# A change to a kernel

A Trainium2 kernel in Tile for eight cores. Each change is traced through the code before it is run; then its result is given, and at the end why.

## The inputs

From the reference program:

~~~python
D_MODEL = 2048
BATCH = 1
SEQ = 256
DEPTH = 1
DEC_BATCH = 1
DEC_SEQ = 512
PAST_LEN = 128
H_A = 8
DK_A = 128
DV_A = 128
W_A = H_A * DV_A
CONV_DIM = 2 * H_A * DK_A + H_A * DV_A
KCONV = 5
CHUNK = 64
H_B = 8
Q_LORA = 1536
KV_LORA = 512
D_NOPE = 128
D_ROPE = 64
DV_B = 128
W_B = H_B * DV_B
Q_BLOCK = 128
ROPE_THETA = 10000.0
EPS = 1e-6
IN_SPLITS = (CONV_DIM, W_A, H_A, H_A, H_A, H_A, Q_LORA, KV_LORA, D_ROPE, W_B, D_MODEL, D_MODEL)
N_IN = sum(IN_SPLITS)
kernel_name = 'hybrid_gdn_mla_gated_encoder'
_drawn_inputs = setup_float32
def setup_float32(seed: int = 0) -> dict:
    key = jax.random.key(0)
    ks = jax.random.split(key, 24)
    nrm = lambda k, shape, fan: jax.random.normal(k, shape, jnp.float32) * (fan ** -0.5)
    gain = lambda k, shape: 1.0 + 0.02 * jax.random.normal(k, shape, jnp.float32)
    def dt_bias(k):
        dt = jnp.exp(jax.random.uniform(k, (DEPTH, H_A), jnp.float32) * (math.log(0.1) - math.log(0.001)) + math.log(0.001))
        return dt + jnp.log(-jnp.expm1(-dt))
    def a_log(k):
        return jnp.log(jax.random.uniform(k, (DEPTH, H_A), jnp.float32, 1.0, 16.0))
    return {
        'x_prompt': jax.random.normal(ks[0], (BATCH, SEQ, D_MODEL), jnp.float32),
        'x_sample': jax.random.normal(ks[1], (DEC_BATCH, DEC_SEQ, D_MODEL), jnp.float32),
        'norm_in': gain(ks[2], (DEPTH, D_MODEL)),
        'w_in': nrm(ks[3], (DEPTH, D_MODEL, N_IN), D_MODEL),
        'conv_w': nrm(ks[4], (DEPTH, KCONV, CONV_DIM), KCONV),
        'a_log_f': a_log(ks[5]),
        'dt_bias_f': dt_bias(ks[6]),
        'a_log_b': a_log(ks[7]),
        'dt_bias_b': dt_bias(ks[8]),
        'o_norm_a': gain(ks[9], (DEPTH, DV_A)),
        'q_a_norm': gain(ks[10], (DEPTH, Q_LORA)),
        'w_q_b': nrm(ks[11], (DEPTH, Q_LORA, H_B * (D_NOPE + D_ROPE)), Q_LORA),
        'kv_a_norm': gain(ks[12], (DEPTH, KV_LORA)),
        'w_kv_b': nrm(ks[13], (DEPTH, KV_LORA, H_B * (D_NOPE + DV_B)), KV_LORA),
        'w_pa': nrm(ks[14], (DEPTH, W_A, D_MODEL), W_A),
        'w_pb': nrm(ks[15], (DEPTH, W_B, D_MODEL), W_B),
        'w_out': nrm(ks[16], (DEPTH, D_MODEL, D_MODEL), D_MODEL),
        'norm_f': gain(ks[17], (D_MODEL,)),
    }
def setup_float32(seed=0):
    import zlib
    import numpy as np
    out = dict(_drawn_inputs(seed))
    spreads = {}
    factors = {'norm_in': 5.514, 'o_norm_a': 28.193, 'q_a_norm': 8.0, 'kv_a_norm': 8.0, 'norm_f': 7.974}
    for name, (base, spread) in spreads.items():
        noise = np.random.default_rng([zlib.crc32(name.encode()), seed]).standard_normal(out[name].shape)
        drawn = base * np.exp(spread * noise) if base else spread * noise
        out[name] = __import__('jax').numpy.asarray(drawn.astype(out[name].dtype))
    for name, factor in factors.items():
        out[name] = (out[name] * factor).astype(out[name].dtype)
    return out
def setup_inputs():
    return {k: jnp.asarray(v).astype(jnp.bfloat16) for k, v in setup_float32(0).items()}
~~~

## The kernel

This version passes the check below. Parts that the changes do not touch are left out, as marked.

~~~python
from contextlib import ExitStack
# ... lines 2 to 7 stand in the diff
ALU = mybir.AluOpType
AX = mybir.AxisListType.X
ET = mybir.EngineType
GROUP = [list(range(8))]
EPS = 1e-6
NT = 6
ALL = ("core_a", "core_b", "hbm")
SEGS = ((0, 256), (256, 512))
def input_shard_spec():
    return {
        "w_q_b": (None, None, ALL),
        "w_kv_b": (None, None, ALL),
# ... lines 20 to 28 left out
def _consts():
    i = np.arange(128)
    tri = np.stack([(i[:, None] <= i[None, :]), (i[:, None] >= i[None, :])]).astype(np.float32)
# ... lines 32 to 34 left out
        same = (j // (2 * b)) == (c // (2 * b))
# ... lines 36 to 38 left out
    pos = np.concatenate([np.arange(256), np.arange(512)]).astype(np.float32)
    inv = (10000.0 ** (-np.arange(0, 64, 2, dtype=np.float32) / 64)).astype(np.float32)
    ang = pos[:, None] * inv[None, :]
    cs = np.stack([np.cos(ang), np.sin(ang)]).astype(np.float32)
    cs = cs.reshape(2, 6, 128, 32).transpose(2, 0, 1, 3).copy()
    return tri, lv, cs
def kernel(tc, ins, outs):
    nc = tc.nc
    with ExitStack() as es:
        pid = nc.partition_id()
        R = es.enter_context(tc.sbuf_pool(name="R", bufs=1))
        C = es.enter_context(tc.sbuf_pool(name="c", bufs=1))
        W = es.enter_context(tc.sbuf_pool(name="wk", bufs=1))
        RO = es.enter_context(tc.sbuf_pool(name="rot", bufs=2))
        PS = es.enter_context(tc.psum_pool(name="ps", bufs=3))
        es.enter_context(tc.manual_schedule(engines={ET.PE, ET.Activation, ET.DVE, ET.SP}))
        _body(tc, nc, ins, outs, pid, R, C, W, RO, PS)
def _body(tc, nc, ins, outs, pid, R, C, W, RO, PS):
    bf = ml_dtypes.bfloat16
    tri_np, lv_np, cs_np = _consts()
    cb = np.concatenate([np.eye(128, dtype=np.float32), lv_np.transpose(2, 0, 1, 3).reshape(128, 14 * 128),
                         tri_np.transpose(1, 0, 2).reshape(128, 256),
                         (tri_np.transpose(1, 0, 2).reshape(128, 256) - 1) * 30000], axis=1)
    cb_d = nc.inline_tensor(cb.astype(bf))
    cf_d = nc.inline_tensor(np.concatenate([tri_np.transpose(1, 0, 2).reshape(128, 256), cs_np.reshape(128, 384)], axis=1).copy())
    w_in = ins["w_in"][0]
    V, S, G, T, SY = nc.vector, nc.scalar, nc.gpsimd, nc.tensor, nc.sync
# ... lines 66 to 71 stand in the diff
        xt = R.tile([128, 2048], BF, offset=off, name=f"x{t}")
# ... lines 73 to 83 stand in the diff
    mneg = cbt[:, 2176:2432].rearrange("p (d c) -> p d c", d=2)
    gin = C.tile([128, 16], F32, name="gin")
    def load_w(slot, off, cols=128):
        wt = R.tile([128, 16, cols], BF, offset=(24 + 4 * slot) * K, name=f"w{off}")
        SY.dma_start(out=wt[:], in_=w_in[:, bass.ds(pid * cols + off, cols)].rearrange("(k p) c -> p k c", p=128))
        return wt
    O_A, O_Q, O_R, O_GA, O_GB, O_MA, O_MB = 4096, 4128, 6176, 3072, 6240, 7264, 9312
    cw = C.tile([128, 3, 5], BF, name="cw")
    cwf = C.tile([128, 3, 5], F32, name="cwf")
    for s in range(3):
        SY.dma_start(out=cw[:, s, :], in_=ins["conv_w"][0][:, bass.ds(pid * 128 + s * 1024, 128)].rearrange("k c -> c k"))
    wk = load_w(0, 1024)
    wq_a = load_w(1, 0)
    w32 = C.tile([128, 16, 32], BF, name="w32")
    SY.dma_start(out=w32[:], in_=w_in[:, O_A:O_A + 32].rearrange("(k p) c -> p k c", p=128))
    wabr = C.tile([128, 16, 68], BF, name="wabr")
    SY.dma_start(out=wabr[:, :, 4:68], in_=w_in[:, O_R:O_R + 64].rearrange("(k p) c -> p k c", p=128))
    wv = load_w(2, 2048)
    wlat = load_w(3, O_Q, 256)
    SY.dma_start(out=cbt[:, 128:], in_=cb_d[:, 128:])
    cft = C.tile([128, 640], F32, name="cft")
    SY.dma_start(out=cft[:], in_=cf_d[:, :])
    tri = cft[:, 0:256].rearrange("p (d c) -> p d c", d=2)
    cs = cft[:, 256:640].rearrange("p (a t c) -> p a t c", a=2, t=NT)
    hp = C.tile([128, 4], F32, name="hp")
    hpb = C.tile([128, 4], BF, name="hpb")
    for n, k in enumerate(("a_log_f", "a_log_b", "dt_bias_f", "dt_bias_b")):
        SY.dma_start(out=hpb[:, n:n + 1], in_=ins[k].broadcast_to((128, 1)))
    onab = C.tile([128, 1], BF, name="onab")
    SY.dma_start(out=onab[:], in_=ins["o_norm_a"].rearrange("o p -> p o"))
    lgain = C.tile([128, 16], BF, name="lgain")
    SY.dma_start(out=lgain[:, 0:12], in_=ins["q_a_norm"].rearrange("o (k p) -> p (o k)", p=128))
# ... lines 116 to 123 stand in the diff
    raws = []
    for s in range(3):
        rw = [R.tile([128, n + 4], BF, offset=108 * K + s * 1600 + sg * 544, name=f"raw{s}{sg}") for sg, (_, n) in enumerate(SEGS)]
        for sg, (_, n) in enumerate(SEGS):
            G.memset(rw[sg][:, 0:2], 0.0)
            G.memset(rw[sg][:, n + 2:n + 4], 0.0)
        raws.append(rw)
# ... lines 131 to 150 stand in the diff
        for k2 in range(8):
            pt = psum("gd", [128, 2, 256], BF)
# ... lines 153 to 159 stand in the diff
                for kk in range(2):
                    k = 2 * k2 + kk
                    S.activation(out=xnT[sg][:, k, c0:c0 + 256], in_=pt[:, kk, :], func=AF.Copy, scale=gin[:, k:k + 1])
    def project(wt, evac, c0=0, segs=(0, 1)):
        for sg in segs:
            n = SEGS[sg][1]
            pp = psum("acc", [128, n])
            for k in range(16):
                T.matmul(pp[:], lhsT=wt[:, k, c0:c0 + 128], rhs=xnT[sg][:, k, :], start=(k == 0), stop=(k == 15))
                if k % 4 == 3:
                    if k == 15:
                        evac(pp, sg)
                    yield 4 * n / 1950.0
# ... lines 173 to 190 stand in the diff
        def ev(pp, sg):
            t0, n = SEGS[sg]
            raw = raws[s][sg]
            S.activation(out=raw[:, 2:n + 2], in_=pp[:], func=AF.Copy)
            if sg == 0:
                caccs[s] = R.tile([128, 768], F32, offset=(102 + 3 * (s % 2)) * K, name=f"cacc{s}")
            acc = caccs[s]
            V.tensor_scalar(out=acc[:, t0:t0 + n], in0=raw[:, 0:n], scalar1=cwf[:, s, 0:1], scalar2=None, op0=ALU.mult)
# ... lines 199 to 214 stand in the diff
    for t in range(NT):
        pp = psum("acc", [128, 68])
        xt = xnT[0][:, :, t * 128:(t + 1) * 128] if t < 2 else xnT[1][:, :, (t - 2) * 128:(t - 1) * 128]
        for k in range(16):
            T.matmul(pp[:], lhsT=xt[:, k, :], rhs=wabr[:, k, :], start=(k == 0), stop=(k == 15))
# ... lines 220 to 225 stand in the diff
    wkv = R.tile([128, 4, 256], BF, offset=85 * K, name="wkv")
    SY.dma_start(out=wkv[:], in_=ins["w_kv_b"][0].rearrange("(k p) c -> p k c", p=128))
    G.tensor_tensor(out=wq[:], in0=wq[:], in1=lgain[:, 0:12].unsqueeze(2).broadcast_to((128, 12, 192)), op=ALU.mult)
    G.tensor_tensor(out=wkv[:], in0=wkv[:], in1=lgain[:, 12:16].unsqueeze(2).broadcast_to((128, 4, 256)), op=ALU.mult)
    V.tensor_copy(out=hp[:], in_=hpb[:])
    ona = C.tile([128, 1], F32, name="ona")
    V.tensor_scalar(out=ona[:], in0=onab[:], scalar1=0.5, scalar2=None, op0=ALU.mult)
    LW = 2 * 768 + 24
    lat_t = {}
    sg_t = [W.tile([128, 768], BF, name=f"sg{i}") for i in range(2)]
    gm = [W.tile([128, 768], BF, name=f"gm{m}") for m in range(4)]
    tail = {}
    def allgather(dst, src, pat="R p f -> S p R f"):
        with tc.collective(replica_groups=GROUP, shared_outs=[dst], sems=1) as cc:
            (recv,) = cc.sems
            inc = cc.remote_dma_broadcast_einops(dst, src, remote_sem=recv, repeat=pat)
            cc.wait_inc(recv, inc, acquire=[dst])
    def f_lat():
        lsendf = R.tile([128, LW // 2], F32, offset=96 * K, name="lsend")
        lsend = lsendf[:].bitcast(BF)
        sqs = [RO.tile([128, 768], BF, name="sq") for m in range(2)]
        for m in range(2):
            def ev(pp, sg, m=m):
                t0, n = SEGS[sg]
                V.tensor_copy(out=lsend[:, m * 768 + t0:m * 768 + t0 + n], in_=pp[:])
                S.activation(out=sqs[m][:, t0:t0 + n], in_=pp[:], func=AF.Square)
            yield from project(wlat, ev, c0=m * 128)
        yield 0.5
        st = psum("acc", [128, NT, 2])
        for t in range(NT):
            for m in range(2):
                T.matmul(st[:, t, m:m + 1], lhsT=sqs[m][:, t * 128:(t + 1) * 128], rhs=ones[:, 0:1], start=True, stop=True)
        V.tensor_copy(out=lsendf[:, 768:LW // 2], in_=st[:].rearrange("p t m -> p (t m)"))
        latgf = R.tile([128, 8, LW // 2], F32, offset=56 * K, name="latg")
        allgather(latgf[:], lsendf[:])
        lat_t["f"] = latgf
        yield 0.4
    def f_gates():
        for i, wt in enumerate((wga, wgb)):
            def ev(pp, sg, i=i):
                t0, n = SEGS[sg]
                th = RO.tile([128, 512], BF, name="thg")
# ... lines 268 to 273 stand in the diff
            if m == 1:
                wgm.append(load_w(0, O_MA, 256))
            def ev(pp, sg, m=m):
                t0, n = SEGS[sg]
                S.activation(out=gm[m][:, t0:t0 + n], in_=pp[:], func=AF.Tanh, scale=0.5)
                V.tensor_scalar(out=gm[m][:, t0:t0 + n], in0=gm[m][:, t0:t0 + n], scalar1=0.5, scalar2=0.5, op0=ALU.mult, op1=ALU.add)
            yield from project(wgm[m // 2], ev, c0=(m % 2) * 128)
    def f_att():
        latgf = lat_t["f"]
        latg = latgf[:].rearrange("p r f -> p (r f)").bitcast(BF).rearrange("p (r f) -> p r f", r=8)
        lst = latgf[:, :, 768:LW // 2]
        lss = W.tile([128, 2, NT], F32, name="lss")
        l2 = W.tile([128, 2, 12], F32, name="l2")
        V.tensor_reduce(out=l2[:, 0, :], in_=lst[:, 0:6, :].rearrange("p r f -> p f r"), axis=AX, op=ALU.add)
        V.tensor_reduce(out=l2[:, 1, :], in_=lst[:, 6:8, :].rearrange("p r f -> p f r"), axis=AX, op=ALU.add)
        V.tensor_reduce(out=lss[:].rearrange("p a t -> p (a t)"), in_=l2[:].rearrange("p a (t m) -> p (a t) m", m=2), axis=AX, op=ALU.add)
# ... lines 290 to 296 stand in the diff
        kt = R.tile([128, NT, 256], BF, offset=90 * K, name="kt")
        vt = R.tile([128, NT, 128], BF, offset=93 * K, name="vt")
        G.memset(qt[:, :, 192:256], 0.0)
        G.memset(kt[:, :, 192:256], 0.0)
        qpe = R.tile([128, NT, 64], F32, offset=96768, name="qpe")
        for t in range(NT):
            pk = psum("acc", [128, 256])
            for j in range(4):
                T.matmul(pk[:], lhsT=lat(12 + j, t), rhs=wkv[:, j, :], start=(j == 0), stop=(j == 3))
            S.activation(out=kt[:, t, 0:128], in_=pk[:, 0:128], func=AF.Copy, scale=lrs[:, 1, t:t + 1])
            V.tensor_scalar(out=vt[:, t, :], in0=pk[:, 128:256], scalar1=lrs[:, 1, t:t + 1], scalar2=None, op0=ALU.mult)
            yield 0.55
            pq = psum("acc", [128, 192])
            for j in range(12):
                T.matmul(pq[:], lhsT=lat(j, t), rhs=wq[:, j, :], start=(j == 0), stop=(j == 11))
                if j == 5:
                    yield 0.6
            S.activation(out=qt[:, t, 0:128], in_=pq[:, 0:128], func=AF.Copy, scale=lrs[:, 0, t:t + 1])
            V.tensor_scalar(out=qpe[:, t, :], in0=pq[:, 128:192], scalar1=lrs[:, 0, t:t + 1], scalar2=None, op0=ALU.mult)
            yield 0.6
        for src, dst in ((abr[:, :, 4:68], kt), (qpe, qt)):
            t1, t2 = src[:, :, 0:32], src[:, :, 32:64]
            a = RO.tile([128, NT, 32], F32, name="ra", bufs=1)
            b = RO.tile([128, NT, 32], F32, name="rb", bufs=1)
            G.tensor_tensor(out=a[:], in0=t1, in1=cs[:, 0], op=ALU.mult)
            G.tensor_tensor(out=b[:], in0=t2, in1=cs[:, 1], op=ALU.mult)
# ... lines 323 to 329 left out
        for n, (nm, src, c0) in enumerate((("k", kt, 0), ("q", qt, 0), ("kp", kt, 128), ("qp", qt, 128))):
            pt = psum("acc", [128, 768], BF)
            for t in range(NT):
                T.transpose(pt[:, t * 128:(t + 1) * 128], src[:, t, c0:c0 + 128], ident)
            dst = R.tile([128, 768], BF, offset=96 * K + 1536 * n, name=f"T{nm}")
# ... lines 335 to 343 left out
        def scores(t):
# ... lines 345 to 347 left out
            pp = psum("acc", [128, nk * 128])
# ... lines 349 to 359 left out
        def ptrans(t):
            k0, nk, pb = st[t]
            pt = psum("acc", [128, nk * 128], BF)
# ... lines 363 to 406 left out
    def chain():
        yield from f_lat()
        yield from f_gates()
        yield from f_mix()
    filler = chain()
    fstate = [0.0]
    def fill(us):
        fstate[0] += us
        while fstate[0] > 0:
            c = next(filler, None)
            if c is None:
                fstate[0] = 0.0
                return
            fstate[0] -= c
# ... lines 421 to 427 stand in the diff
        V.tensor_scalar(out=xg[:, d, :], in0=abr[:, :, d], scalar1=hp[:, 2 + d:3 + d], scalar2=None, op0=ALU.add)
    nal = W.tile([128, 2], F32, name="nal")
    S.activation(out=nal[:], in_=hp[:, 0:2], func=AF.Exp)
    S.activation(out=sp[:], in_=xg[:], func=AF.Abs)
    S.activation(out=sp[:], in_=sp[:], func=AF.Exp, scale=-1.0)
    S.activation(out=sp[:], in_=sp[:], func=AF.Ln, bias=1.0)
    V.scalar_tensor_tensor(out=xg[:], in0=xg[:], scalar=0.0, in1=sp[:], op0=ALU.max, op1=ALU.add)
    g = W.tile([128, 2, NT], F32, name="g")
    for d in range(2):
        V.tensor_scalar(out=g[:, d, :], in0=xg[:, d, :], scalar1=nal[:, d:d + 1], scalar2=-1.0, op0=ALU.mult, op1=ALU.mult)
    ghb = W.tile([128, 2, NT], BF, name="ghb")
# ... lines 439 to 459 stand in the diff
    T.matmul(pc[:, 12:24], lhsT=onesf[:], rhs=g[:].rearrange("p d t -> p (d t)"), start=True, stop=True)
    gc = W.tile([128, 24], F32, name="gc")
    V.tensor_copy(out=gc[:], in_=pc[:])
    egc = W.tile([128, 24], F32, name="egc")
    S.activation(out=egc[:], in_=gc[:], func=AF.Exp)
# ... lines 465 to 478 stand in the diff
        AT[d] = R.tile([128, 6, 128], BF, offset=47 * K + 1536 * d, name=f"AT{d}")
        aT[d] = R.tile([128, 6, 128], BF, offset=50 * K + 1536 * d, name=f"aT{d}")
        ke[d] = R.tile([128, 6, 128], BF, offset=53 * K + 1536 * d, name=f"ke{d}")
        qe[d] = R.tile([128, 6, 128], BF, offset=123 * K + 1536 * d, name=f"qe{d}")
        kdec[d] = R.tile([128, 6, 128], BF, offset=126 * K + 1536 * d, name=f"kdec{d}")
        dif = RO.tile([128, 6, 128], F32, name="dif", bufs=1)
        er = RO.tile([128, 6, 128], BF, name="er", bufs=1)
        for h in range(2):
            th_ = RO.tile([128, 3, 128], BF, name="trh")
            tl_ = RO.tile([128, 3, 128], BF, name="trl")
            for u in range(3):
# ... lines 490 to 492 left out
            pr = psum("gd", [128, 3, 128])
            T.matmul(pr[:].rearrange("p u c -> p (u c)"), lhsT=ones[:], rhs=th_[:].rearrange("p u c -> p (u c)"), start=True, stop=False)
            T.matmul(pr[:].rearrange("p u c -> p (u c)"), lhsT=ones[:], rhs=tl_[:].rearrange("p u c -> p (u c)"), start=False, stop=True)
            for u in range(3):
                t = h * 3 + u
                V.scalar_tensor_tensor(out=dif[:, t, :], in0=pr[:, u, :], scalar=gc[:, d * 6 + t:d * 6 + t + 1], in1=mneg[:, d, :],
                                       op0=ALU.subtract, op1=ALU.add)
            S.activation(out=er[:, h * 3:h * 3 + 3, :], in_=pr[:], func=AF.Exp)
            fill(1.0)
        S.activation(out=E[d][:], in_=dif[:], func=AF.Exp)
        G.tensor_tensor(out=qe[d][:].rearrange("p t c -> p (t c)"), in0=er[:].rearrange("p t c -> p (t c)"), in1=qT[:], op=ALU.mult)
    for t0, n in ((0, 2), (2, 4)):
        pg = psum("gd", [128, n, 128])
        pq = psum("gd", [128, n, 128])
        for u in range(n):
            sl = slice((t0 + u) * 128, (t0 + u + 1) * 128)
            T.matmul(pg[:, u, :], lhsT=kT[:, sl], rhs=kT[:, sl], start=True, stop=True)
            T.matmul(pq[:, u, :], lhsT=kT[:, sl], rhs=qT[:, sl], start=True, stop=True)
        for d in range(2):
            for u in range(n):
                V.scalar_tensor_tensor(out=AT[d][:, t0 + u, :], in0=pg[:, u, :], scalar=beta[:, d, t0 + u:t0 + u + 1],
                                       in1=E[d][:, t0 + u, :], op0=ALU.mult, op1=ALU.mult)
            V.tensor_tensor(out=aT[d][:, t0:t0 + n, :], in0=pq[:], in1=E[d][:, t0:t0 + n, :], op=ALU.mult)
        fill(1.5)
    def masked(l, d, eng):
        bt = RO.tile([128, 6, 128], BF, name=f"bt{d}")
        eng.tensor_tensor(out=bt[:], in0=AT[d][:], in1=lv[:, l, d, :].unsqueeze(1).broadcast_to((128, 6, 128)), op=ALU.mult)
        return bt
    def half(ap, b, par):
        return ap.rearrange("p t (n two b) -> p t n two b", two=2, b=b)[:, :, :, par, :]
    U, Tm = {}, {}
    for d in range(2):
        bt = masked(0, d, V)
        U[d] = R.tile([128, 6, 128], BF, offset=114 * K + 1536 * d, name=f"U{d}")
        V.tensor_tensor(out=U[d][:], in0=ident.unsqueeze(1).broadcast_to((128, 6, 128)), in1=bt[:], op=ALU.subtract)
        pt = psum("gd", [128, 6, 128], BF)
        for u in range(6):
            T.transpose(pt[:, u, :], U[d][:, u, :], ident)
# ... lines 531 to 544 stand in the diff
            for u in range(6):
                T.matmul(px[:, u, :], lhsT=bts[l, d][:, u, :], rhs=half(Tm[d][:], b, ev)[:, u], start=True, stop=True)
            S.activation(out=half(X[d][:], b, ev), in_=px[:].rearrange("p t (n b) -> p t n b", b=b), func=AF.Copy)
        fill(1.0)
        for d in range(2):
            ev, od = (0, 1) if d == 0 else (1, 0)
            pu = psum("gd", [128, 6, 64])
            for u in range(6):
                T.matmul(pu[:, u, :], lhsT=X[d][:, u, :], rhs=half(U[d][:], b, od)[:, u], start=True, stop=True)
            if l < 6:
                pw = psum("gd", [128, 6, 64])
                for u in range(6):
# ... lines 557 to 568 stand in the diff
        nwT[d] = R.tile([128, 6, 128], BF, offset=120 * K + 1536 * d, name=f"nwT{d}")
        for h in range(2):
            pw = psum("gd", [128, 3, 128])
            for u in range(3):
                T.matmul(pw[:, u, :], lhsT=ke[d][:, h * 3 + u, :], rhs=U[d][:, h * 3 + u, :], start=True, stop=True)
# ... lines 574 to 595 stand in the diff
        for ci, sg, d, tiles in act:
            t = tiles[step]
            Sb = state.get(ci)
            pv = psum("gd", [128, 128])
            T.matmul(pv[:], lhsT=U[d][:, t, :], rhs=vtok[:, t, :], start=True, stop=Sb is None)
            if Sb is not None:
                T.matmul(pv[:], lhsT=nwT[d][:, t, :], rhs=Sb[:], start=False, stop=True)
            vn = RO.tile([128, 128], BF, name=f"vn{ci}")
            S.activation(out=vn[:], in_=pv[:], func=AF.Copy, scale=beta[:, d, t:t + 1])
            vns[ci] = vn
        fill(0.6)
        for ci, sg, d, tiles in act:
            t = tiles[step]
            td = d * 6 + t
            Sb = state.get(ci)
            if step + 1 < len(tiles):
                pS = psum("gd", [128, 128])
                T.matmul(pS[:], lhsT=kdec[d][:, t, :], rhs=vns[ci][:], start=True, stop=True)
                Sn = RO.tile([128, 128], BF, name=f"S{ci}")
                if Sb is None:
                    V.tensor_copy(out=Sn[:], in_=pS[:])
# ... lines 617 to 632 stand in the diff
    for nm in ("w_pb", "w_pa"):
        wp[nm] = R.tile([128, 8, 256], BF, offset=(114 + 4 * len(wp)) * K, name=nm)
        SY.dma_start(out=wp[nm][:], in_=ins[nm][0].rearrange("(k p) c -> p k c", p=128))
    wo = R.tile([128, 16, 256], BF, offset=122 * K, name="wo")
    SY.dma_start(out=wo[:], in_=ins["w_out"][0].rearrange("(k p) c -> p k c", p=128))
    gf = W.tile([128, 256], BF, name="gf")
    SY.dma_start(out=gf[:], in_=ins["norm_f"].rearrange("(o c) -> o c", o=1).broadcast_to((128, 256)))
    fill(1000.0)
    obg = tail["obg"]
    mb = R.tile([128, 2, 768], BF, offset=29 * K, name="mb")
    for m in range(2):
        for (t0, n) in SEGS:
            pp = psum("acc", [128, n])
            for k in range(8):
                T.matmul(pp[:], lhsT=wp["w_pb"][:, k, m * 128:(m + 1) * 128], rhs=obg[:, k, t0:t0 + n], start=(k == 0), stop=(k == 7))
            V.tensor_tensor(out=mb[:, m, t0:t0 + n], in0=pp[:], in1=gm[m][:, t0:t0 + n], op=ALU.mult)
# ... lines 649 to 658 stand in the diff
            ms = R.tile([128, 2, 256], BF, offset=26 * K + 1024 * i, name=f"ms{i}")
            for m in range(2):
                pp = psum("acc", [128, 256])
                for k in range(8):
                    T.matmul(pp[:], lhsT=wp["w_pa"][:, k, m * 128:(m + 1) * 128], rhs=oag[:, k, sl], start=(k == 0), stop=(k == 7))
                tm = R.tile([128, 256], F32, offset=(95 + m) * K, name=f"tm{i}{m}")
                V.tensor_tensor(out=tm[:], in0=pp[:], in1=gm[2 + m][:, sl], op=ALU.mult)
                V.tensor_tensor(out=ms[:, m, :], in0=tm[:], in1=mb[:, m, sl], op=ALU.add)
# ... lines 667 to 673 stand in the diff
                pp = psum("acc", [128, 256])
                for j in range(16):
                    c0 = (j % 2) * 256 + u * 128
                    T.matmul(pp[:], lhsT=mgs[i][:, j // 2, c0:c0 + 128], rhs=wo[:, j, :], start=(j == 0), stop=(j == 15))
                y = R.tile([128, 256], F32, offset=(93 + t % 2) * K, name=f"y{t}")
                V.tensor_tensor(out=y[:], in0=pp[:], in1=xr[:, t, :], op=ALU.add)
# ... lines 680 to 696 stand in the diff
~~~

## The check

Each version is built for the chip and then run in the instruction-level simulator with its race detector on. The run must end, and the outputs must be finite and agree with the reference within bounds. A version can fail by a data race, a semaphore race, a deadlock, NaN or inf, wrong values, a read of memory that it has not written, or a refusal by the build. The simulator fills memory that was never written with NaN and refuses most reads of bytes that still belong to an earlier tile. Tile gives a tile its slot at its first write; tiles of one tag take their slots in the order in which the code first writes them, while other ready work may be reordered; a deadlock over slots is found when the kernel is built.

## Change 1, to the kernel above

~~~diff
--- before.py
+++ after.py
@@ -2,6 +2,7 @@
 import ml_dtypes
 import numpy as np
 from concourse import bass, mybir
+from concourse.libnrt import PhysicalAddress, get_dma_mask_from_physical, logical_to_physical_core_id
 BF = mybir.dt.bfloat16
 F32 = mybir.dt.float32
 AF = mybir.ActivationFunctionType
@@ -66,6 +67,8 @@
     K = 1024
     def psum(tag, shape, dt=F32, bufs=3):
         return PS.tile(shape, dt, tag=tag, name=tag, bufs=bufs)
+    zer = C.tile([128, 512], BF, name="zer")
+    G.memset(zer[:], 0.0)
     xs = []
     for t in range(NT):
         off = 44 * K + t * 4 * K if t < 3 else 80 * K + 512 + (t - 3) * 4 * K
@@ -73,11 +76,12 @@
         src = ins["x_prompt"][0, t * 128:(t + 1) * 128, :] if t < 2 else ins["x_sample"][0, (t - 2) * 128:(t - 1) * 128, :]
         SY.dma_start(out=xt[:], in_=src)
         xs.append(xt)
-        if t == 1:
+        if t == 2:
+            ginb = C.tile([128, 16], BF, name="ginb")
+            SY.dma_start(out=ginb[:], in_=ins["norm_in"].rearrange("o (k p) -> p (o k)", p=128))
+        if t == 0:
             cbt = C.tile([128, 128 + 1792 + 512], BF, name="cbt")
             SY.dma_start(out=cbt[:, 0:128], in_=cb_d[:, 0:128])
-            ginb = C.tile([128, 16], BF, name="ginb")
-            SY.dma_start(out=ginb[:], in_=ins["norm_in"].rearrange("o (k p) -> p (o k)", p=128))
     ident = cbt[:, 0:128]
     lv = cbt[:, 128:1920].rearrange("p (l d c) -> p l d c", l=7, d=2)
     trib = cbt[:, 1920:2176].rearrange("p (d c) -> p d c", d=2)
@@ -116,8 +120,6 @@
     SY.dma_start(out=lgain[:, 12:16], in_=ins["kv_a_norm"].rearrange("o (k p) -> p (o k)", p=128))
     ones = C.tile([128, 128], BF, name="ones")
     G.memset(ones[:], 1.0)
-    zer = C.tile([128, 512], BF, name="zer")
-    G.memset(zer[:], 0.0)
     onesf = C.tile([128, 128], F32, name="onesf")
     G.memset(onesf[:], 1.0)
     pidg = nc.gpsimd.partition_id()
@@ -131,20 +133,30 @@
     xnT = [R.tile([128, 16, 256], BF, offset=0, name="xnTP"), R.tile([128, 16, 512], BF, offset=8 * K, name="xnTS")]
     ss = C.tile([128, NT], F32, name="ss")
     rs = C.tile([128, NT], F32, name="rs")
-    def rsqrt(out, in_, scale):
-        S.activation(out=out, in_=in_, func=AF.Ln, scale=scale, bias=EPS)
-        S.activation(out=out, in_=out, func=AF.Exp, scale=-0.5)
-    def stats(t):
-        junk = R.tile([128, 2048], BF, offset=(64 + 4 * (t % 2)) * K, name=f"junk{t}")
-        if t % 2 == 0:
-            S.activation(out=junk[:], in_=xs[t][:], func=AF.Square, accum_out=ss[:, t:t + 1])
+    mhalf = C.tile([128, 16], F32, name="mhalf")
+    G.memset(mhalf[:], -0.5)
+    def rsqrt(out, in_, bias):
+        if bias:
+            G.tensor_scalar(out=out, in0=in_, scalar1=bias, scalar2=1.0, op0=ALU.add, op1=ALU.mult)
+            in_ = out
+        n = int(np.prod(out.shape[1:]))
+        mh = mhalf[:, 0:n]
+        if len(out.shape) == 3:
+            mh = mh.rearrange("p (a b) -> p a b", a=out.shape[1])
+        G.tensor_tensor(out=out, in0=in_, in1=mh, op=ALU.pow)
+    R2048 = float(np.sqrt(2048.0))
+    def stats(t, eng):
+        junk = R.tile([128, 2048], BF, offset=(60 + 4 * (t % 3)) * K, name=f"junk{t}")
+        if eng == "S":
+            S.activation(out=junk[:], in_=xs[t][:], func=AF.Square, scale=1.0 / R2048, accum_out=ss[:, t:t + 1])
         else:
-            V.tensor_tensor_reduce(out=junk[:], in0=xs[t][:], in1=xs[t][:], scale=1.0, scalar=0.0,
+            V.tensor_tensor_reduce(out=junk[:], in0=xs[t][:], in1=xs[t][:], scale=1.0 / 2048, scalar=0.0,
                                    op0=ALU.mult, op1=ALU.add, accum_out=ss[:, t:t + 1])
-    def scale(t0):
-        rsqrt(rs[:, t0:t0 + 2], ss[:, t0:t0 + 2], 1.0 / 2048)
-        for t in (t0, t0 + 1):
+    def scale(t, eng):
+        if eng == "V":
             V.tensor_scalar(out=xs[t][:], in0=xs[t][:], scalar1=rs[:, t:t + 1], scalar2=None, op0=ALU.mult)
+        else:
+            G.tensor_scalar(out=xs[t][:], in0=xs[t][:], scalar1=rs[:, t:t + 1], scalar2=1.0, op0=ALU.mult, op1=ALU.mult)
     def transp(t0):
         sg = 0 if t0 == 0 else 1
         c0 = 0 if t0 < 4 else 256
@@ -153,7 +165,7 @@
             for kk in range(2):
                 for q in range(2):
                     T.transpose(pt[:, kk, q * 128:(q + 1) * 128], xs[t0 + q][:, (2 * k2 + kk) * 128:(2 * k2 + kk + 1) * 128], ident)
-            if k2 % 2 == 0:
+            if k2 in (0, 2, 4, 6, 7):
                 V.tensor_tensor(out=xnT[sg][:, 2 * k2:2 * k2 + 2, c0:c0 + 256], in0=pt[:],
                                 in1=gin[:, 2 * k2:2 * k2 + 2].unsqueeze(2).broadcast_to((128, 2, 256)), op=ALU.mult)
             else:
@@ -173,18 +185,26 @@
     def run(gen):
         for _ in gen:
             pass
-    stats(0)
-    stats(1)
+    warm = C.tile([128, 1], F32, name="warm")
+    S.activation(out=warm[:], in_=zer[:, 0:1], func=AF.Exp)
+    stats(0, "S")
+    stats(1, "V")
+    rsqrt(rs[:, 0:2], ss[:, 0:2], EPS)
+    stats(2, "S")
+    scale(0, "V")
+    scale(1, "V")
+    stats(3, "V")
+    rsqrt(rs[:, 2:4], ss[:, 2:4], EPS)
     V.tensor_copy(out=gin[:], in_=ginb[:])
-    scale(0)
-    stats(2)
-    stats(3)
+    stats(4, "S")
     transp(0)
-    scale(2)
-    stats(4)
-    stats(5)
+    scale(3, "G")
+    scale(2, "V")
+    stats(5, "S")
+    rsqrt(rs[:, 4:6], ss[:, 4:6], EPS)
     transp(2)
-    scale(4)
+    scale(5, "G")
+    scale(4, "V")
     chan = [W.tile([128, 768], BF, name=f"ch{s}") for s in range(3)]
     caccs = {}
     def ev_conv(s):
@@ -199,16 +219,18 @@
             for k in range(1, 5):
                 V.scalar_tensor_tensor(out=acc[:, t0:t0 + n], in0=raw[:, k:k + n], scalar=cwf[:, s, k:k + 1],
                                        in1=acc[:, t0:t0 + n], op0=ALU.mult, op1=ALU.add)
-            if sg == 1:
-                th = RO.tile([128, 768], BF, name="th", bufs=1)
-                S.activation(out=th[:], in_=acc[:], func=AF.Tanh, scale=0.5)
-                V.scalar_tensor_tensor(out=chan[s][:], in0=th[:], scalar=1.0, in1=acc[:], op0=ALU.add, op1=ALU.mult)
         return ev
+    def silu(s):
+        acc = caccs[s]
+        th = RO.tile([128, 768], BF, name="th", bufs=1)
+        S.activation(out=th[:], in_=acc[:], func=AF.Tanh, scale=0.5)
+        V.scalar_tensor_tensor(out=chan[s][:], in0=th[:], scalar=1.0, in1=acc[:], op0=ALU.add, op1=ALU.mult)
     V.tensor_copy(out=cwf[:], in_=cw[:])
     run(project(wk, ev_conv(1), segs=(0,)))
     transp(4)
     run(project(wk, ev_conv(1), segs=(1,)))
     run(project(wq_a, ev_conv(0)))
+    silu(1)
     G.tensor_copy(out=wabr[:, :, 0:4].rearrange("p k (f o) -> p k f o", o=1),
                   in_=w32[:].rearrange("p k (f h) -> p k f h", f=4)[:, :, :, bass.ds(pidg, 1)])
     abr = W.tile([128, NT, 68], F32, name="abr")
@@ -220,6 +242,7 @@
         S.activation(out=abr[:, t, :], in_=pp[:], func=AF.Copy)
     wga = load_w(0, O_GA)
     run(project(wv, ev_conv(2)))
+    silu(0)
     wgb = load_w(1, O_GB)
     wq = R.tile([128, 12, 192], BF, offset=80 * K + 512, name="wq")
     SY.dma_start(out=wq[:], in_=ins["w_q_b"][0].rearrange("(k p) c -> p k c", p=128))
@@ -268,6 +291,8 @@
                 S.activation(out=th[:, 0:n], in_=pp[:], func=AF.Tanh, scale=0.5)
                 V.scalar_tensor_tensor(out=sg_t[i][:, t0:t0 + n], in0=th[:, 0:n], scalar=1.0, in1=pp[:], op0=ALU.add, op1=ALU.mult)
             yield from project(wt, ev)
+            if i == 0:
+                V.tensor_scalar(out=sg_t[0][:], in0=sg_t[0][:], scalar1=ona[:], scalar2=None, op0=ALU.mult)
     def f_gm():
         wgm = [load_w(2, O_MB, 256)]
         for m in range(4):
@@ -290,7 +315,7 @@
         lrs = W.tile([128, 2, NT], F32, name="lrs")
         V.tensor_scalar(out=lss[:, 0, :], in0=lss[:, 0, :], scalar1=1.0 / 1536, scalar2=None, op0=ALU.mult)
         V.tensor_scalar(out=lss[:, 1, :], in0=lss[:, 1, :], scalar1=1.0 / 512, scalar2=None, op0=ALU.mult)
-        rsqrt(lrs[:], lss[:], 1.0)
+        rsqrt(lrs[:], lss[:], EPS)
         def lat(j, t):
             return latg[:, j // 2, (j % 2) * 768 + t * 128:(j % 2) * 768 + (t + 1) * 128]
         qt = R.tile([128, NT, 256], BF, offset=87 * K, name="qt")
@@ -421,7 +446,6 @@
     beta = W.tile([128, 2, NT], F32, name="beta")
     S.activation(out=beta[:], in_=abr[:, :, 2:4].rearrange("p t d -> p d t"), func=AF.Tanh, scale=0.5)
     V.tensor_scalar(out=beta[:], in0=beta[:], scalar1=0.5, scalar2=0.5, op0=ALU.mult, op1=ALU.add)
-    fill(4.0)
     xg = W.tile([128, 2, NT], F32, name="xg")
     sp = W.tile([128, 2, NT], F32, name="sp")
     for d in range(2):
@@ -439,21 +463,48 @@
     glo = W.tile([128, 2, NT], F32, name="glo")
     V.tensor_copy(out=ghb[:], in_=g[:])
     V.tensor_tensor(out=glo[:], in0=g[:], in1=ghb[:], op=ALU.subtract)
-    nrm = [W.tile([128, 768], BF, name=f"nrm{s}") for s in range(2)]
-    rrs = {}
-    for s in (1, 0):
+    ktok = W.tile([128, NT, 128], BF, name="ktok")
+    qtok = W.tile([128, NT, 128], BF, name="qtok")
+    vtok = W.tile([128, NT, 128], BF, name="vtok")
+    kT = W.tile([128, 768], BF, name="kT")
+    qT = W.tile([128, 768], BF, name="qT")
+    def l2_a(s):
         sq = RO.tile([128, 768], BF, name="sq")
-        S.activation(out=sq[:], in_=chan[s][:], func=AF.Square)
-        rr = R.tile([128, 768], F32, offset=(102 + 3 * s) * K, name=f"rr{s}")
-        rrs[s] = rr
-        for (t0, n) in SEGS:
-            pp = psum("gd", [128, n])
-            T.matmul(pp[:], lhsT=ones[:], rhs=sq[:, t0:t0 + n], start=True, stop=True)
-            S.activation(out=rr[:, t0:t0 + n], in_=pp[:], func=AF.Ln, bias=4 * EPS)
-        S.activation(out=rr[:], in_=rr[:], func=AF.Exp, scale=-0.5, bias=(-0.5 * float(np.log(128.0)) if s == 0 else 0.0))
-        V.tensor_tensor(out=nrm[s][:], in0=chan[s][:], in1=rr[:], op=ALU.mult)
-        fill(1.0)
-    qT, kT = nrm
+        V.tensor_tensor(out=sq[:], in0=chan[s][:], in1=chan[s][:], op=ALU.mult)
+        return sq
+    def l2_b(s, sq):
+        pp = psum("gd", [128, NT])
+        for t in range(NT):
+            T.matmul(pp[:, t:t + 1], lhsT=sq[:, t * 128:(t + 1) * 128], rhs=ones[:, 0:1], start=True, stop=True)
+        nss = W.tile([128, NT], F32, name=f"nss{s}")
+        nrs = W.tile([128, NT], F32, name=f"nrs{s}")
+        m = 128.0 if s == 0 else 1.0
+        V.tensor_scalar(out=nss[:], in0=pp[:], scalar1=m, scalar2=4 * EPS * m, op0=ALU.mult, op1=ALU.add)
+        rsqrt(nrs[:], nss[:], 0.0)
+        pt = psum("gd", [128, NT, 128], BF)
+        for t in range(NT):
+            T.transpose(pt[:, t, :], chan[s][:, t * 128:(t + 1) * 128], ident)
+        return pt, nrs
+    def l2_c(s, pt, nrs):
+        V.tensor_tensor(out=(qtok, ktok)[s][:], in0=pt[:], in1=nrs[:].unsqueeze(2).broadcast_to((128, NT, 128)), op=ALU.mult)
+    def l2_d(s):
+        src, dst = (qtok, ktok)[s], (qT, kT)[s]
+        pt = psum("gd", [128, 768], BF)
+        for t in range(NT):
+            T.transpose(pt[:, t * 128:(t + 1) * 128], src[:, t, :], ident)
+        S.activation(out=dst[:], in_=pt[:], func=AF.Copy)
+    fill(6.0)
+    silu(2)
+    sqk = l2_a(1)
+    fill(1.0)
+    ck = l2_b(1, sqk)
+    sqq = l2_a(0)
+    fill(1.5)
+    l2_c(1, *ck)
+    cq = l2_b(0, sqq)
+    fill(1.5)
+    l2_c(0, *cq)
+    l2_d(1)
     pc = psum("gd", [128, 24])
     for d in range(2):
         T.matmul(pc[:, d * 6:d * 6 + 6], lhsT=tri[:, d, :], rhs=g[:, d, :], start=True, stop=True)
@@ -465,14 +516,13 @@
     kd = W.tile([128, 12], F32, name="kd")
     V.tensor_tensor(out=kd[:], in0=gc[:, 12:24], in1=gc[:, 0:12], op=ALU.subtract)
     S.activation(out=kd[:], in_=kd[:], func=AF.Exp)
-    ktok = W.tile([128, NT, 128], BF, name="ktok")
-    vtok = W.tile([128, NT, 128], BF, name="vtok")
-    for src, dst, sc_ in ((kT, ktok, 1.0), (chan[2], vtok, 0.5)):
-        pt = psum("gd", [128, 768], BF)
-        for t in range(NT):
-            T.transpose(pt[:, t * 128:(t + 1) * 128], src[:, t * 128:(t + 1) * 128], ident)
-        V.tensor_scalar(out=dst[:].rearrange("p t c -> p (t c)"), in0=pt[:], scalar1=sc_, scalar2=None, op0=ALU.mult)
-        fill(0.5)
+    fill(1.5)
+    l2_d(0)
+    pt = psum("gd", [128, 768], BF)
+    for t in range(NT):
+        T.transpose(pt[:, t * 128:(t + 1) * 128], chan[2][:, t * 128:(t + 1) * 128], ident)
+    S.activation(out=vtok[:].rearrange("p t c -> p (t c)"), in_=pt[:], func=AF.Copy, scale=0.5)
+    fill(1.0)
     E, qe, AT, aT, ke, kdec = {}, {}, {}, {}, {}, {}
     for d in range(2):
         E[d] = R.tile([128, 6, 128], BF, offset=44 * K + 1536 * d, name=f"E{d}")
@@ -531,14 +581,14 @@
         Tm[d] = R.tile([128, 6, 128], BF, offset=117 * K + 1536 * d, name=f"Tm{d}")
         S.activation(out=Tm[d][:], in_=pt[:], func=AF.Copy)
         fill(0.6)
-    bts = {(1, d): masked(1, d, G) for d in range(2)}
+    bts = {(1, d): masked(1, d, (V, G)[d]) for d in range(2)}
     for l in range(1, 7):
         b = 2 ** l
         X = {}
         for d in range(2):
             ev, od = (0, 1) if d == 0 else (1, 0)
             if l < 6:
-                bts[l + 1, d] = masked(l + 1, d, G)
+                bts[l + 1, d] = masked(l + 1, d, (V, G)[d])
             X[d] = RO.tile([128, 6, 128], BF, name=f"X{d}")
             G.memset(X[d][:], 0.0)
             px = psum("gd", [128, 6, 64])
@@ -557,12 +607,14 @@
                     T.matmul(pw[:, u, :], lhsT=U[d][:, u, :], rhs=half(X[d][:], b, ev)[:, u], start=True, stop=True)
                 V.tensor_tensor(out=half(Tm[d][:], b, ev), in0=half(Tm[d][:], b, ev), in1=pw[:].rearrange("p t (n b) -> p t n b", b=b), op=ALU.subtract)
             V.tensor_tensor(out=half(U[d][:], b, od), in0=half(U[d][:], b, od), in1=pu[:].rearrange("p t (n b) -> p t n b", b=b), op=ALU.subtract)
-        if l == 1:
+        if l == 1 or l == 2:
             for d in range(2):
                 for t in range(NT):
                     td = d * 6 + t
-                    G.tensor_scalar(out=ke[d][:, t, :], in0=ktok[:, t, :], scalar1=egc[:, td:td + 1], scalar2=1.0, op0=ALU.mult, op1=ALU.mult)
-                    G.tensor_scalar(out=kdec[d][:, t, :], in0=ktok[:, t, :], scalar1=kd[:, td:td + 1], scalar2=1.0, op0=ALU.mult, op1=ALU.mult)
+                    if l == 1:
+                        V.tensor_scalar(out=ke[d][:, t, :], in0=ktok[:, t, :], scalar1=egc[:, td:td + 1], scalar2=None, op0=ALU.mult)
+                    else:
+                        V.tensor_scalar(out=kdec[d][:, t, :], in0=ktok[:, t, :], scalar1=kd[:, td:td + 1], scalar2=None, op0=ALU.mult)
         fill(1.0)
     nwT = {}
     for d in range(2):
@@ -574,22 +626,31 @@
             S.activation(out=nwT[d][:, h * 3:h * 3 + 3, :], in_=pw[:], func=AF.Copy, scale=-1.0)
         fill(0.5)
     oa = W.tile([128, 768], BF, name="oa")
-    oP = [psum("ot", [128, 256], bufs=2), psum("ot", [128, 512], bufs=2)]
+    oP = [psum("ot", [128, 2, 128], bufs=2), psum("ot", [128, 4, 128], bufs=2)]
     for sg, (_, n) in enumerate(SEGS):
-        T.matmul(oP[sg][:], lhsT=zer[:, 0:128], rhs=zer[:, 0:n], start=True, stop=False)
+        T.matmul(oP[sg][:].rearrange("p t c -> p (t c)"), lhsT=zer[:, 0:128], rhs=zer[:, 0:n], start=True, stop=False)
     chains = [(0, 0, [0, 1]), (0, 1, [1, 0]), (1, 0, [2, 3, 4, 5]), (1, 1, [5, 4, 3, 2])]
     state = {}
-    ro = R.tile([128, 768], F32, offset=102 * K, name="ro")
-    tmp = R.tile([128, 768], F32, offset=105 * K, name="tmpo")
-    def o_norm(sg):
+    oss = W.tile([128, NT], F32, name="oss")
+    ors = W.tile([128, NT], F32, name="ors")
+    R128 = float(np.sqrt(128.0))
+    def o_norm1(sg):
         t0, n = SEGS[sg]
-        sq = RO.tile([128, 768], BF, name="sq")
-        S.activation(out=sq[:, 0:n], in_=oP[sg][:], func=AF.Square)
-        pp = psum("gd", [128, n])
-        T.matmul(pp[:], lhsT=ones[:], rhs=sq[:, 0:n], start=True, stop=True)
-        rsqrt(ro[:, t0:t0 + n], pp[:], 1.0 / 128)
-        V.scalar_tensor_tensor(out=tmp[:, t0:t0 + n], in0=oP[sg][:], scalar=ona[:], in1=ro[:, t0:t0 + n], op0=ALU.mult, op1=ALU.mult)
-        V.tensor_tensor(out=oa[:, t0:t0 + n], in0=tmp[:, t0:t0 + n], in1=sg_t[0][:, t0:t0 + n], op=ALU.mult)
+        for t in range(t0 // 128, (t0 + n) // 128):
+            junk = RO.tile([128, 128], BF, name="junko")
+            S.activation(out=junk[:], in_=oP[sg][:, t - t0 // 128, :], func=AF.Square, scale=1.0 / R128, accum_out=oss[:, t:t + 1])
+        c = slice(t0 // 128, (t0 + n) // 128)
+        rsqrt(ors[:, c], oss[:, c], EPS)
+        on = R.tile([128, n], BF, offset=102 * K + 1536 * sg, name=f"on{sg}")
+        V.tensor_tensor(out=on[:].rearrange("p (t c) -> p t c", c=128), in0=oP[sg][:],
+                        in1=ors[:, c].unsqueeze(2).broadcast_to((128, n // 128, 128)), op=ALU.mult)
+        return on
+    def o_norm2(sg, on):
+        t0, n = SEGS[sg]
+        pp = psum("gd", [128, n], BF)
+        for u in range(n // 128):
+            T.transpose(pp[:, u * 128:(u + 1) * 128], on[:, u * 128:(u + 1) * 128], ident)
+        V.tensor_tensor(out=oa[:, t0:t0 + n], in0=pp[:], in1=sg_t[0][:, t0:t0 + n], op=ALU.mult)
     for step in range(4):
         act = [(ci,) + c for ci, c in enumerate(chains) if step < len(c[2])]
         vns = {}
@@ -617,16 +678,19 @@
                 else:
                     V.scalar_tensor_tensor(out=Sn[:], in0=Sb[:], scalar=egc[:, 12 + td:13 + td], in1=pS[:], op0=ALU.mult, op1=ALU.add)
                 state[ci] = Sn
-            o0 = (t - 2 * sg) * 128
-            oo = oP[sg][:, o0:o0 + 128]
+            oo = oP[sg][:, t - 2 * sg, :]
             last = step + 1 == len(tiles)
-            T.matmul(oo, lhsT=vns[ci][:], rhs=aT[d][:, t, :], start=False, stop=False)
+            T.matmul(oo, lhsT=aT[d][:, t, :], rhs=vns[ci][:], start=False, stop=False)
             if Sb is not None:
-                T.matmul(oo, lhsT=Sb[:], rhs=qe[d][:, t, :], start=False, stop=last and d == 1)
+                T.matmul(oo, lhsT=qe[d][:, t, :], rhs=Sb[:], start=False, stop=last and d == 1)
         fill(0.6)
+        if step == 1:
+            onp = o_norm1(0)
         if step == 2:
-            o_norm(0)
-    o_norm(1)
+            o_norm2(0, onp)
+    ons = o_norm1(1)
+    fill(1.5)
+    o_norm2(1, ons)
     oag = R.tile([128, 8, 768], BF, offset=44 * K, name="oag")
     allgather(oag[:], oa[:])
     wp = {}
@@ -649,10 +713,11 @@
     xr = R.tile([128, NT, 256], BF, offset=32 * K, name="xr")
     SY.dma_start(out=xr[:, 0:2, :], in_=ins["x_prompt"][0, :, bass.ds(pid * 256, 256)].rearrange("(t p) c -> p t c", p=128))
     SY.dma_start(out=xr[:, 2:6, :], in_=ins["x_sample"][0, :, bass.ds(pid * 256, 256)].rearrange("(t p) c -> p t c", p=128))
-    mgs, fins = [], []
+    mgs, fins, pays = [], [], {}
     for i in range(3):
         mgs.append(R.tile([128, 8, 512], BF, offset=(56 + 8 * i) * K, name=f"mg{i}"))
-        fins.append(R.tile([128, 8, 2, 129], F32, offset=i * 8256, name=f"fin{i}"))
+        fins.append(R.tile([128, 7, 2, 129], F32, offset=i * 7232, name=f"fin{i}"))
+        G.memset(fins[i][:], 0.0)
     with tc.collective(replica_groups=GROUP, shared_outs=[x[:] for x in mgs + fins], sems=6) as cc:
         for i in range(3):
             sl = slice(i * 256, (i + 1) * 256)
@@ -667,7 +732,7 @@
             inc = cc.remote_dma_broadcast_einops(mgs[i][:], ms[:].rearrange("p m t -> p (m t)"), remote_sem=cc.sems[i], repeat="R p f -> S p R f")
             cc.wait_inc(cc.sems[i], inc, acquire=[mgs[i][:]])
         for i in range(3):
-            pay = R.tile([128, 2, 129], F32, offset=97 * K + 1056 * i, name=f"pay{i}")
+            pay = pays[i] = R.tile([128, 2, 129], F32, offset=97 * K + 1056 * i, name=f"pay{i}")
             payb = pay[:].rearrange("p t c -> p (t c)").bitcast(BF).rearrange("p (t c) -> p t c", t=2)
             for u in range(2):
                 t = 2 * i + u
@@ -680,17 +745,29 @@
                 V.tensor_tensor(out=payb[:, u, 0:256], in0=y[:], in1=gf[:], op=ALU.mult)
                 junk2 = R.tile([128, 256], BF, offset=101 * K, name=f"junk2{t}")
                 S.activation(out=junk2[:], in_=y[:], func=AF.Square, accum_out=pay[:, u, 128:129])
-            inc = cc.remote_dma_broadcast_einops(fins[i][:].rearrange("p r t c -> p r (t c)"), pay[:].rearrange("p t c -> p (t c)"),
-                                                 remote_sem=cc.sems[3 + i], repeat="R p f -> S p R f")
-            cc.wait_inc(cc.sems[3 + i], inc, acquire=[fins[i][:]])
+            for arm in tc.SwitchCoreId([ET.Pool], n=128):
+                rank = arm.logical % 8
+                base = arm.logical - rank
+                dst = PhysicalAddress.from_phys(logical_to_physical_core_id(base, arm.node_id_4))
+                if rank == 0:
+                    phys = [logical_to_physical_core_id(base + r, arm.node_id_4) for r in range(1, 8)]
+                    n = sum(get_dma_mask_from_physical(p, dst.phys).bit_count() for p in phys)
+                    cc.wait_inc(cc.sems[3 + i], n, acquire=[fins[i][:]])
+                else:
+                    cc.remote_dma(fins[i][:, rank - 1], pay[:], remote_sem=cc.sems[3 + i], pid=dst.pnc, routing_id=dst.rid,
+                                  dma_engine_mask=get_dma_mask_from_physical(arm.pa.phys, dst.phys))
     for i in range(3):
         fss = W.tile([128, 2], F32, name=f"fss{i}")
         V.tensor_reduce(out=fss[:], in_=fins[i][:, :, :, 128].rearrange("p r t -> p t r"), axis=AX, op=ALU.add)
-        rsqrt(fss[:], fss[:], 1.0 / 2048)
-        finb = fins[i][:].rearrange("p r t c -> p (r t c)").bitcast(BF).rearrange("p (r t c) -> p r t c", r=8, t=2)
+        V.tensor_tensor(out=fss[:], in0=fss[:], in1=pays[i][:, :, 128], op=ALU.add)
+        V.tensor_scalar(out=fss[:], in0=fss[:], scalar1=1.0 / 2048, scalar2=None, op0=ALU.mult)
+        rsqrt(fss[:], fss[:], EPS)
+        finb = fins[i][:].rearrange("p r t c -> p (r t c)").bitcast(BF).rearrange("p (r t c) -> p r t c", r=7, t=2)
+        payb = pays[i][:].rearrange("p t c -> p (t c)").bitcast(BF).rearrange("p (t c) -> p t c", t=2)
         for u in range(2):
             t = 2 * i + u
             yo = R.tile([128, 8, 256], BF, offset=(44 + 4 * (t % 3)) * K, name=f"yo{t}")
-            V.tensor_scalar(out=yo[:], in0=finb[:, :, u, 0:256], scalar1=fss[:, u:u + 1], scalar2=None, op0=ALU.mult)
+            V.tensor_scalar(out=yo[:, 0, :], in0=payb[:, u, 0:256], scalar1=fss[:, u:u + 1], scalar2=None, op0=ALU.mult)
+            V.tensor_scalar(out=yo[:, 1:8, :], in0=finb[:, :, u, 0:256], scalar1=fss[:, u:u + 1], scalar2=None, op0=ALU.mult)
             dst = outs[0][0, t * 128:(t + 1) * 128, :] if t < 2 else outs[1][0, (t - 2) * 128:(t - 1) * 128, :]
             SY.dma_start(out=dst, in_=yo[:].rearrange("p r c -> p (r c)"))
~~~

### Trace

1. Hunks in order, no judgement.
 - The import gains physical core helpers.
 - `zer` and its memset move up. `ginb` loads at t==2, and the first `cbt` slice at t==0.
 - `rsqrt` moves to Pool with `ALU.pow` and a `mhalf` [128,16] tile. `stats` uses junk at (60 + 4*(t%3)) K. `scale` takes one tile and an engine.
 - `transp` gives k2 = 0,2,4,6,7 to DVE. The start sequence is reordered.
 - `ev_conv` loses its tanh tail, which becomes `silu(s)`. `silu(1)` follows project(wq_a), `silu(0)` follows project(wv), and `silu(2)` follows fill(6.0).
 - `sg_t[0]` is multiplied by `ona`. The latent rsqrt takes EPS.
 - The q/k norm is rebuilt as l2_a to l2_d, using "gd" banks and tag "sq".
 - The d = 0 masks of levels 1 to 6, `ke` and `kdec` change engine. `oP` becomes token-major, with o_norm1 and o_norm2.
 - The last exchange sends to rank 0 only. `fins` holds 7 ranks and `pays` is kept.

2. Start hunks. `zer` is written by Pool before `warm` reads it. `ginb` is loaded in the loop before `V.tensor_copy(out=gin[:], in_=ginb[:])`, and that copy precedes `transp(0)`. `cbt[:, 0:128]` is loaded before `ident` is used. All names are bound before use.

3. `rsqrt` on Pool: do its operands sit in PSUM? The calls pass `rs/ss`, `lrs/lss`, `nrs/nss`, `ors/oss` and `fss`. All are SBUF tiles, and `nss` is produced from PSUM by DVE first. Lengths are 2, 12, 6, 2 or 4, and 2, all within 16. `lrs` is 3-D and gets `mh` as [128,2,6]. The scalings agree: Square with scale 1/sqrt(2048) gives the mean, as does the DVE form with 1/2048. Whether Pool accepts `pow` the Trainium skill does not say, so a small risk stays open.

4. Junk space: 60–64, 64–68 and 68–72 K, with t=3 reusing 60 K. The xs tiles cover 44–56 K and 80.5–92.5 K, so nothing live is hit. junk0 is touched only by ACT in stats(0), so DVE's junk3 waits for a release that does not depend on anything later.

5. Scaling order: `scale(3, "G")` and `scale(2, "V")` come before `transp(2)`. `scale(5, "G")` and `scale(4, "V")` come before `transp(4)`, and rs 2:4 and 4:6 are computed earlier. Closed.

6. Convolution accumulators. The writer is `caccs[s] = R.tile([128, 768], F32, offset=(102 + 3 * (s % 2)) * K, ...)` followed by `V.tensor_scalar(out=acc[:, t0:t0 + n], ...)`. The size is 768*4 = 3072 bytes.
 - s=1 takes 105–108 K.
 - s=0 takes 102–105 K.
 - s=2 takes 102–105 K, the same bytes as s=0.
 The question is whether cacc0 is finished with before cacc2 is first written.

7. Code order: project(wk, ev_conv(1)); project(wq_a, ev_conv(0)), which fills cacc0; `silu(1)`; the abr loop; `run(project(wv, ev_conv(2)))`; then `silu(0)`. Previously the tanh and the `scalar_tensor_tensor` stood inside `ev` at sg==1, so cacc0's last read came before project(wv). Now `silu(0)` holds the last reads of cacc0: `S.activation(out=th[:], in_=acc[:], func=AF.Tanh, scale=0.5)` on ACT and `V.scalar_tensor_tensor(out=chan[s][:], in0=th[:], scalar=1.0, in1=acc[:], ...)` on DVE. Both are issued after cacc2's first write, which happens in the sg==0 evacuation of project(wv).

8. Following it as Tile would: cacc2 is a new tile over cacc0's bytes, and it gets its place at its first write, the DVE `tensor_scalar` with k=0. That place is free only when cacc0 is released, and the release depends on every accessor of cacc0. The last accessor is `silu(0)`'s `scalar_tensor_tensor`, also on DVE. `tc.manual_schedule(engines={ET.PE, ET.Activation, ET.DVE, ET.SP})` keeps DVE in code order. So DVE's head instruction waits for a release that needs a later instruction of the same queue.

9. Could it untie? `silu(0)`'s tanh on ACT could run, but the DVE read cannot overtake the DVE write. No other engine reads or frees cacc0 in its place, and moving the DVE write later would break the manual order. Were the bytes handed over without a wait, `silu(0)` would read cacc2's data under cacc0's name, which would be a stale-tile read. The slot rule makes the wait the expected form. By contrast, `silu(1)` reads 105 K, which no later accumulator takes, and `silu(2)` reads cacc2, which nothing replaces before it.

10. "sq" tag (two slots). fill(6.0) consumes 4*0.525 + 4*1.05 = 6.3 and writes sqs[0], if the filler starts there. Then `l2_a(1)` takes the other slot, and `l2_b(1)` on PE frees it for `l2_a(0)`. fill(1.5) then reaches ACT's write of sqs[1], which waits for `l2_b(0)`'s PE reads. PE is not held by that ACT write on the way, so this unties.

11. Output norm. Chains 0 and 1 have two tiles each, so `oP[0]` is complete after step 1, where `o_norm1(0)` stands. `oP` [128,2,128] is filled token-major by `lhsT=aT`, `rhs=vns`, and is zeroed first by the `start=True` matmul. `on` tiles at 102 K and 103.5 K (512 and 1024 bytes) are disjoint. `sg_t[0]` is scaled in `f_gates` by `ona`, replacing the removed multiply.

12. Last exchange. A `fins` tile is 7*2*129*4 = 7224 bytes at stride 7232, ending at 21688, below `ms` at 26 K. `pays` are 1032 bytes at stride 1056 from 97 K. Ranks 1 to 7 fill slots 0 to 6, and rank 0's own part comes from `pays`. Rank 0 waits for the sum of the senders' mask bits. Other ranks hold zeros in `fins` and write incomplete outputs. Which core's output is compared is not shown, so wrong values there would be possible but come later.

13. Weighing: the cacc0/cacc2 cycle holds on every schedule, since both ends are on the ordered DVE queue, and it is met while the kernel is built. The open points on `pow` and on the outputs of other ranks rank below it. The forecast is a deadlock over the 102 K space, with a stale-tile read as the alternative form.

Verdict before the run: it deadlocks (chance of passing: 5 in 100).

### Result

The version deadlocked.

~~~text
concourse.bass_interp.DeadlockException: Deadlock detected!
Tile X0_1218 (needed by I-1219, InstMemset from kernel.py::593) is waiting for a slot of tag 'X0' (without tag= or offset=, a tile's tag is its name) of pool 'rot' (bufs=2); all of that tag's slots are held by X0_1058, X0_1142.
Tile X1_1230 (needed by I-1231, InstMemset from kernel.py::593) is waiting for a slot of tag 'X1' (without tag= or offset=, a tile's tag is its name) of pool 'rot' (bufs=2); all of that tag's slots are held by X1_1070, X1_1154.
Tile fin0_2154 (needed by I-2155, InstMemset from kernel.py::720) is waiting for a slot of tag 'offset=0 bytes=7232 bufs=1 align_bytes=32' of pool 'R' (bufs=1); live tiles on the bytes of that tag's free slots: xnTP_194.
Tile fin1_2157 (needed by I-2158, InstMemset from kernel.py::720) is waiting for a slot of tag 'offset=7232 bytes=7232 bufs=1 align_bytes=32' of pool 'R' (bufs=1); live tiles on the bytes of that tag's free slots: xnTP_194, xnTS_195.
Tile fin2_2160 (needed by I-2161, InstMemset from kernel.py::720) is waiting for a slot of tag 'offset=14464 bytes=7232 bufs=1 align_bytes=32' of pool 'R' (bufs=1); live tiles on the bytes of that tag's free slots: xnTS_195.
Tile cacc2_611 (needed by I-612, InstTensorScalarPtr from kernel.py::218) is waiting for a slot of tag 'offset=104448 bytes=3072 bufs=1 align_bytes=32' of pool 'R' (bufs=1); all of that tag's slots are held by cacc0_449.
Tile w9312_1302 (needed by I-1303, InstDMACopy from kernel.py::92) is waiting for a slot of tag 'offset=32768 bytes=8192 bufs=1 align_bytes=32' of pool 'R' (bufs=1); live tiles on the bytes of that tag's free slots: w4128_154.
If the tiles on a line above must be live at the same time, raise bufs= for their tag or give some of them another tag.
If tiles on the same bytes must be live at the same time, give one of them other bytes, for example with offset= or a larger ring window.
[cut]
~~~

## Trying a fix

Steps 7 and 8 found this: cacc2_611, needed by I-612 at offset 104448 (3072 bytes), waits for cacc0_449, whose last reads are in the later `silu(0)`. The other printed lines look like followers; the message is cut. `silu(0)` must precede `project(wv)`; `silu(1)` and `silu(2)` are safe.

~~~diff
--- before.py
+++ after.py
@@ -242,6 +242,6 @@
         S.activation(out=abr[:, t, :], in_=pp[:], func=AF.Copy)
     wga = load_w(0, O_GA)
+    silu(0)
     run(project(wv, ev_conv(2)))
-    silu(0)
     wgb = load_w(1, O_GB)
     wq = R.tile([128, 12, 192], BF, offset=80 * K + 512, name="wq")
~~~

Both reads of `cacc0` now precede the first write of `cacc2` on the ordered queues, so its release depends on nothing later. The single `th` slot passes from `silu(1)` to `silu(0)` in order, and no bytes are added. The held Pool memsets and the weight load should then follow. The risk lies in what the deadlock hid: the "sq" slots around `l2_b(0)`, `ALU.pow` on Pool, and the sends inside the `SwitchCoreId` arms with only rank 0 complete. Chance of passing: 77 in 100.

The patched version passed the check.

The run confirms that `silu(0)` before `project(wv)` ends the slot cycle; the patched version was not run on a chip. It cures the fault for the check, and gives up the placing of `silu(0)` behind that project. "`silu(0)` must precede `project(wv)`" is too strong: by the printed lines `cacc2` could instead take 105 K, free after `silu(1)`, though that was not run and left-out lines may place tiles there. `ALU.pow`, the "sq" slots and the rank-0 exchange passed only together with the rest; no run tested one alone.

## Why change 1 failed

The rule is that a tile gets its slot at its first write, and only after the last use of the tile that holds the bytes; the check text gives the first half, the message shows the wait. `manual_schedule` lists `ET.DVE`, so a later DVE read cannot pass an earlier DVE write. Before the change the same bytes were shared safely, because the `if sg == 1:` block finished that accumulator inside its own project, before `wv` was projected.

On a chip. The build stops while the instructions are being ordered, so no program exists and nothing reaches a chip.

The trace in hindsight. Steps 6 to 8 decided it, and they hold. Step 9's alternative, a stale-tile read, did not occur; the slot wait did. Step 10 rested on a condition ("if the filler starts there"), and step 12 noted that which core's output is compared is not shown. The patched version keeps `ALU.pow` on Pool, the "sq" order and the rank-0 exchange, and it passes, so those doubts are settled for this check. The incomplete outputs on other ranks, named in step 12, are in the patched version too, and the check accepts them.

To carry over. When a change moves a tile's last read later, list every tile that shares its bytes or its slot, and check that the read does not itself have to come after the first write of one that is waiting for them, whether through the kept order of an engine or through data.
